# A change to a kernel

A Trainium2 kernel in raw Bass. Each change is traced through the code before it is run; then its result is given, and at the end why.

## The inputs

From the reference program:

~~~python
D_MODEL = 1024
BATCH = 1
SEQ = 512
DEPTH = 1
CONV_CH = D_MODEL
CONV_WIDTH = 31
HEAD_DIM = 64
N_Q_HEADS = D_MODEL // HEAD_DIM
N_KV_HEADS = N_Q_HEADS // 8
GROUP = N_Q_HEADS // N_KV_HEADS
WINDOW = 128
ROT_DIM = HEAD_DIM // 4
ROPE_THETA = 500000.0
W_CONV_COLS = 2 * CONV_CH
W_Q_COLS = N_Q_HEADS * HEAD_DIM
W_KV_COLS = N_KV_HEADS * HEAD_DIM
W_GATE_COLS = 2 * D_MODEL
IN_COLS = W_CONV_COLS + W_Q_COLS + 2 * W_KV_COLS + W_GATE_COLS
N_EXPERTS = 32
TOP_K = 4
D_EXPERT = D_MODEL
SWIGLU_LIMIT = 7.0
SWIGLU_ALPHA = 1.702
EXPERT_BLOCK = 128
RMS_EPS = 1e-5
LN_EPS = 1e-5
kernel_name = "hybrid_conformer_swa_sink_moe_block"
F32 = jnp.float32
_drawn_inputs = setup_inputs
def setup_inputs(seed: int = 0) -> dict:
    key = jax.random.key(seed)
    ks = jax.random.split(key, 20)
    L, D, C, E, F = DEPTH, D_MODEL, CONV_CH, N_EXPERTS, D_EXPERT
    nrm = lambda k, shape, fan: jax.random.normal(k, shape, F32) * (fan ** -0.5)
    x = jax.random.normal(ks[0], (BATCH, SEQ, D), F32)
    positions = jnp.broadcast_to(jnp.arange(SEQ, dtype=jnp.int32), (BATCH, SEQ))
    return {
        "x": x,
        "positions": positions,
        "g_mix_norm": 1.0 + 0.02 * jax.random.normal(ks[1], (L, D), F32),
        "w_in": nrm(ks[2], (L, D, IN_COLS), D),
        "w_dw": nrm(ks[3], (L, CONV_WIDTH, C), CONV_WIDTH),
        "b_dw": 0.01 * jax.random.normal(ks[4], (L, C), F32),
        "g_conv_ln": 1.0 + 0.02 * jax.random.normal(ks[5], (L, C), F32),
        "b_conv_ln": 0.01 * jax.random.normal(ks[6], (L, C), F32),
        "w_conv_out": nrm(ks[7], (L, C, D), C),
        "attn_sinks": 0.5 * jax.random.normal(ks[8], (L, N_Q_HEADS), F32),
        "w_attn_out": nrm(ks[9], (L, N_Q_HEADS * HEAD_DIM, D), N_Q_HEADS * HEAD_DIM),
        "w_out": nrm(ks[10], (L, D, D), D),
        "g_ffn_norm": 1.0 + 0.02 * jax.random.normal(ks[11], (L, D), F32),
        "w_router": nrm(ks[12], (L, D, E), D),
        "b_router": 0.01 * jax.random.normal(ks[13], (L, E), F32),
        "w_mlp1": nrm(ks[14], (L, E, D, 2 * F), D),
        "b_mlp1": 0.01 * jax.random.normal(ks[15], (L, E, 2 * F), F32),
        "w_mlp2": nrm(ks[16], (L, E, F, D), F),
        "b_mlp2": 0.01 * jax.random.normal(ks[17], (L, E, D), F32),
        "g_final": 1.0 + 0.02 * jax.random.normal(ks[18], (D,), F32),
    }
def setup_inputs(seed=0):
    import zlib
    import numpy as np
    out = dict(_drawn_inputs(seed))
    spreads = {}
    factors = {'b_conv_ln': 2.803, 'attn_sinks': 5.901, 'b_mlp1': 8.0, 'b_mlp2': 8.0, 'g_final': 2.906}
    for name, (base, spread) in spreads.items():
        noise = np.random.default_rng([zlib.crc32(name.encode()), seed]).standard_normal(out[name].shape)
        drawn = base * np.exp(spread * noise) if base else spread * noise
        out[name] = __import__('jax').numpy.asarray(drawn.astype(out[name].dtype))
    for name, factor in factors.items():
        out[name] = (out[name] * factor).astype(out[name].dtype)
    return out
~~~

## The kernel

This version passes the check below. Parts that the changes do not touch are left out, as marked.

~~~python
from contextlib import ExitStack
import numpy as np
import concourse.bass as bass
from concourse import mybir
F32 = mybir.dt.float32
F32R = mybir.dt.float32r
BF16 = mybir.dt.bfloat16
I32 = mybir.dt.int32
ALU = mybir.AluOpType
ACT = mybir.ActivationFunctionType
AX = mybir.AxisListType
P = 128
D = 1024
SEQ = 512
TT = SEQ // P
KB = D // P
TAPS = 31
HALO = TAPS - 1
CW = SEQ + HALO
HEADS = 16
KV = 2
HD = 64
WIN = 128
SCALE = HD ** -0.5
EPS = 1e-5
E = 32
# ... lines 27 to 30 left out
FC = 256
LIMIT = 7.0
ALPHA = 1.702
# ... lines 34 to 40 stand in the diff
def used(n):
    return n + 1 if isinstance(n, int) and n < SKIP else n
def loads(n):
    return n // NSLOT + 1 - (n > SKIP and n % NSLOT == SKIP % NSLOT)
def upper(t, n):
    return (t.hi_early if n < C_COUT else t.hi_late)[(used(n) - 1) % 2]
K_ID, K_MEAN, K_ONE, K_ROT, K_MASK = 0, 128, 256, 384, 512
# ... lines 48 to 53 left out
K_W = K_E + E
B_TRI, B_ONE, B_SLOT = 0, 128, 256
HOT = NG * P + CAP
B_TOK = B_SLOT + HOT
B_W = B_TOK + TT * 3
V_DW, V_BDW, V_GLN, V_BLN, V_GMIX, V_BR = 0, 248, 256, 264, 272, 280
# ... lines 60 to 70 left out
class Chain:
    def __init__(self, eng, sem):
        self.eng, self.sem, self.n = eng, sem, 0
    def add(self, ins):
        ins.then_inc(self.sem, 1)
        self.n += 1
    def sync(self, back=0, base=0):
        self.eng.wait_ge(self.sem, base + self.n - back)
    def link(self, ins, base=0):
        self.add(ins)
        self.sync(0, base)
def at(ap3, i):
    return ap3[:, bass.ds(i, 1), :].rearrange("p a n -> p (a n)")
def halves(ap, n):
    return ap.rearrange("p (a n) -> p a n", n=n)
# ... lines 86 to 88 left out
def dense_half(nc, t):
    bank = t.bank
    ident = t.kf[:, K_ID:K_ID + P]
    eps = t.eps[:, 0:1]
    with nc.Block() as block:
        @block.sync
        def _(sp):
            sp.dma_start(t.kf[:, :], t.d_kf).then_inc(t.s_const, 16)
            for q in range(4):
                sp.dma_start(t.xT[:, 2 * q:2 * q + 2, :], t.d_xT[:, 2 * q:2 * q + 2, :]).then_inc(t.s_xT[q], 16)
            for s in range(NSLOT):
                sp.dma_start(t.wring[:, s, :], t.d_dense[s]).then_inc(t.s_w[s], 16)
            with sp.Fori(1, C_KV // NSLOT) as r:
                for s in range(NSLOT):
                    sp.wait_ge(t.s_prod, (r - 1) * NSLOT + s + 1)
                    sp.dma_start(t.wring[:, s, :], t.d_dense[bass.ds(r * NSLOT + s, 1)].rearrange("a p n -> (a p) n")).then_inc(t.s_w[s], 16)
            for n in range(C_KV, C_GATE + NSLOT):
                if n != SKIP:
                    if n - NSLOT != SKIP:
                        sp.wait_ge(t.s_prod, used(n - NSLOT))
                    sp.dma_start(t.wring[:, n % NSLOT, :], t.d_dense[n]).then_inc(t.s_w[n % NSLOT], 16)
            with sp.Fori(C_GATE // NSLOT + 1, N_CHUNK // NSLOT) as r:
                for s in range(NSLOT):
                    sp.wait_ge(t.s_prod, (r - 1) * NSLOT + s)
                    sp.dma_start(t.wring[:, s, :], t.d_dense[bass.ds(r * NSLOT + s, 1)].rearrange("a p n -> (a p) n")).then_inc(t.s_w[s], 16)
            sp.wait_ge(t.s_prod, used(C_WOUT - 1))
# ... lines 115 to 120 left out
            sp.wait_ge(t.s_prod, used(N_CHUNK - 1))
            for k in range(KB - 2, KB):
                sp.dma_start(t.w1[:, k, :], t.d_w1[0, k * P:(k + 1) * P, :]).then_inc(t.s_w1[k], 16)
# ... lines 124 to 134 stand in the diff
            pool.memset(t.cT[:, :, 0:HALO], 0.0).then_inc(t.s_zero, 1)
            pool.memset(t.kT[:, :, 0:WIN], 0.0).then_inc(t.s_zero, 1)
            pool.memset(t.v[:, 0, :], 0.0).then_inc(t.s_zero, 1)
            def zero_rows():
# ... lines 139 to 141 left out
                pool.dma_start(t.d_acc[SEQ:SEQ + P, :], t.zrow[:, :]).then_inc(t.s_scat, 48)
# ... lines 143 to 145 left out
            def rest(x, hi, lo, k, count):
                pool.wait_ge(t.s_hi, count)
                pool.tensor_tensor(lo[:, k, :], x[:, k, :], hi[:, k, :].bitcast(F32), ALU.subtract).then_inc(t.s_lo, 1)
            for n in range(2):
                weight_rest(n, upper(t, n), n + 1)
# ... lines 151 to 153 left out
            for n in range(2, NSLOT):
                weight_rest(n, upper(t, n), n + 1)
            with pool.Fori(1, C_KV // NSLOT) as r:
                for s in range(NSLOT):
                    weight_rest(s, upper(t, s), r * NSLOT + s + 1)
# ... lines 159 to 164 stand in the diff
                weight_rest(n % NSLOT, upper(t, n), used(n))
            for k in range(KB):
                n = C_AOUT + 2 + k
                weight_rest(n % NSLOT, upper(t, n), used(n))
                rest(t.mix, t.mix_hi, t.mix_lo, k, 2 * KB + k + 1)
            for n in range(C_WOUT + 2, N_CHUNK):
                weight_rest(n % NSLOT, upper(t, n), used(n))
        @block.scalar
        def _(act):
            act.dma_start(t.kb32[:, :], t.d_kb).then_inc(t.s_const, 16)
            act.dma_start(t.chan[:, :], t.d_chan).then_inc(t.s_const, 16)
# ... lines 176 to 178 left out
            def weight_upper(slot, hi, loaded):
                act.wait_ge(t.s_w[slot], loaded)
                act.activation(hi, t.wring[:, slot, :], ACT.Copy).then_inc(t.s_whi, 1)
            for k in range(0, KB, 2):
                act.wait_ge(t.s_xT[k // 2], 16)
                act.activation(t.uT[:, k, :], t.xT[:, k, :], ACT.Square).then_inc(t.s_sq, 1)
# ... lines 185 to 188 left out
            act.activation(t.rstd[:, :], bank[7][:, :], ACT.Sqrt, bias=eps).then_inc(t.s_root, 1)
            for k in range(KB):
                act.wait_ge(t.s_uT, k + 1)
                act.activation(t.u_hi[:, k, :], t.uT[:, k, :], ACT.Copy).then_inc(t.s_hi, 1)
            act.wait_ge(t.s_ang, 2)
            act.activation(t.sin[:, :], t.ang[:, :], ACT.Sin).then_inc(t.s_rope, 1)
            act.activation(t.cos[:, :], t.cos[:, :], ACT.Sin, bias=t.kf[:, K_HALFPI:K_HALFPI + 1], scale=-1.0).then_inc(t.s_rope, 1)
            with act.Fori(0, C_Q // NSLOT) as r:
                for s in range(NSLOT):
                    act.wait_ge(t.s_prod, r * 4 + s + 1)
                    if s % 2 == 0:
                        act.activation(t.cT[:, bass.ds(r * 2 + s // 2, 1), HALO:CW].rearrange("p a n -> p (a n)"), bank[s][:, :], ACT.Copy).then_inc(t.s_evac, 1)
                    else:
                        act.activation(at(t.gates, r * 2 + s // 2 + KB), bank[s][:, :], ACT.Sigmoid).then_inc(t.s_evac, 1)
                    weight_upper((s + 2) % 4, upper(t, s), (r + (s + 2) // 4) * 16 + 16)
            with act.Fori(0, KB // NSLOT) as r:
                for s in range(NSLOT):
                    act.wait_ge(t.s_prod, r * 4 + s + C_Q + 1)
                    act.activation(at(t.qT, r * 4 + s), bank[s][:, :], ACT.Copy).then_inc(t.s_evac, 1)
                    weight_upper((s + 2) % 4, upper(t, s), (r + C_Q // 4 + (s + 2) // 4) * 16 + 16)
            for n, out in ((C_KV, t.kT[:, 0, WIN:]), (C_KV + 1, t.kT[:, 1, WIN:]), (C_KV + 2, t.vT[:, :])):
                act.wait_ge(t.s_prod, n + 1)
                act.activation(out, bank[n % NSLOT][:, :], ACT.Copy).then_inc(t.s_evac, 1)
                m = n + 2 if n + 2 < SKIP else n + 3
                weight_upper(m % NSLOT, upper(t, m), 16 * loads(m))
            for n in range(C_GATE, C_COUT):
                i = n - C_GATE
                act.wait_ge(t.s_prod, used(n))
                if i >= KB:
                    act.wait_ge(t.s_gated, i - KB + 1)
                act.activation(t.gates[:, i, :], bank[n % NSLOT][:, :], ACT.Sigmoid).then_inc(t.s_evac, 1)
                if n + 2 < C_COUT:
                    weight_upper((n + 2) % NSLOT, upper(t, n + 2), 16 * loads(n + 2))
                if i == 0:
                    act.wait_ge(t.s_vt, 1)
                    act.activation(t.v[:, 1:, :], halves(bank[4][:, :], P), ACT.Copy).then_inc(t.s_v, 1)
                for k in range(4 * (i - I_MEAN), 4 * (i - I_MEAN) + 4) if i in (I_MEAN, I_MEAN + 1) else ():
                    act.wait_ge(t.s_cent, k + 1)
                    act.activation(t.xT[:, k, :], t.cv[:, k, :], ACT.Square).then_inc(t.s_lnsq, 1)
# ... lines 228 to 243 stand in the diff
                    act.activation(t.sm[:, u % 2, x, :], t.sm[:, u % 2, x, :], ACT.Exp, bias=t.negm[:, u, x:x + 1],
# ... lines 245 to 253 stand in the diff
                act.wait_ge(t.s_pv, u + 1)
                act.activation(heads_of(t.o_hi, u), halves(bank[6][:, 0:2 * WIN], WIN), ACT.Copy).then_inc(t.s_eo, 1)
                if u + 2 < NU:
                    exponentials(u + 2)
                if u % 2 == 0:
                    n = C_COUT + u // 2 + 1
                    if u:
                        act.wait_ge(t.s_prod, used(n - 2))
                    weight_upper(n % NSLOT, upper(t, n), 16 * loads(n))
            n = C_AOUT + 1
            act.wait_ge(t.s_prod, used(n - 2))
            weight_upper(n % NSLOT, upper(t, n), 16 * loads(n))
            act.wait_ge(t.s_pt, 2 * NU)
            act.dma_start(t.gffn[:, :], t.d_gffn.partition_broadcast(P)).then_inc(t.s_late, 16)
            act.dma_start(t.b2[:, :], t.d_b2).then_inc(t.s_late, 16)
            act.dma_start(t.b1all[:, :], t.d_b1).then_inc(t.s_late, 16)
            for n in range(C_AOUT + 2, N_CHUNK):
                act.wait_ge(t.s_prod, used(n - 2))
                weight_upper(n % NSLOT, upper(t, n), 16 * loads(n))
                k = n - C_AOUT - 2
# ... lines 274 to 286 stand in the diff
            act.wait_ge(t.s_top, 1)
            for j in range(TT):
                act.activation(t.gexp[:, j, :], t.logits[:, j, :], ACT.Exp, bias=t.nv1[:, j:j + 1]).then_inc(t.s_gexp, 1)
        @block.tensor
        def _(pe):
# ... lines 292 to 295 left out
            def product(out, s, hi, count, rhs_hi, rhs_lo, ks=range(KB), ready=False):
                pe.wait_ge(t.s_wlo, count)
                for k in ks:
                    if ready:
                        pe.wait_ge(t.s_lo, k + 1)
                    mm = parts(out, hi[:, k * P:(k + 1) * P], t.wlo[:, s, k * P:(k + 1) * P], rhs_hi[:, k, :], rhs_lo[:, k, :], k == 0, k == KB - 1)
                if KB - 1 in ks:
                    mm.then_inc(t.s_prod, 1)
# ... lines 304 to 310 left out
            with pe.Fori(1, C_KV // NSLOT) as r:
                for s in range(NSLOT):
                    pe.wait_ge(t.s_evac, r * 4 + s - 3)
                    product(bank[s][:, :], s, upper(t, s), r * 4 + s + 1, t.u_hi, t.u_lo)
            for n in range(C_KV, SKIP):
                pe.wait_ge(t.s_evac, n - 3)
                product(bank[n % NSLOT][:, :], n % NSLOT, upper(t, n), used(n), t.u_hi, t.u_lo)
            for n in range(C_GATE, C_COUT):
                s, i = n % NSLOT, n - C_GATE
                if i == I_MEAN:
                    pe.wait_ge(t.s_conv, KB)
                    for k in range(KB):
                        mm = pe.matmul(bank[6][:, :], t.kf[:, K_MEAN:K_MEAN + P], t.cv[:, k, :], start=(k == 0), stop=(k == KB - 1))
                    mm.then_inc(t.s_stat, 1)
                if i == I_VAR:
                    for k in range(KB):
                        pe.wait_ge(t.s_lnsq, k + 1)
                        mm = pe.matmul(bank[7][:, :], t.kf[:, K_MEAN:K_MEAN + P], t.xT[:, k, :], start=(k == 0), stop=(k == KB - 1))
                    mm.then_inc(t.s_stat, 1)
                pe.wait_ge(t.s_evac, n - 3 if n < C_GATE + 3 else n - NSLOT)
                product(bank[s][:, :], s, upper(t, n), used(n), t.u_hi, t.u_lo)
                if i == 0:
                    pe.wait_ge(t.s_evac, SKIP)
                    for j in range(TT):
# ... lines 335 to 341 stand in the diff
                        else:
                            pe.wait_ge(t.s_v, 1)
                        pe.matmul(bank[4 + j % 2][:, :], t.kf[:, K_ROT:K_ROT + P], src, start=True, stop=True).then_inc(t.s_swap, 1)
            def scores(u):
                hp, blk, kv = (u // 8) * 4 + (u % 2) * 2, (u // 2) % 4, u // 8
                if u == 0:
                    pe.wait_ge(t.s_evac, C_COUT - 1)
                    pe.wait_ge(t.s_rot, KB + KV)
# ... lines 350 to 352 left out
                for x in range(2):
                    for half in range(2):
                        rows = slice(half * HD, half * HD + HD)
                        mm = pe.matmul(bank[2 * (u % 2) + half][:, x * 2 * WIN:(x + 1) * 2 * WIN], t.qT[rows, hp + x, blk * WIN:(blk + 1) * WIN],
                                       t.kT[rows, kv, blk * WIN:(blk + 2) * WIN], start=True, stop=True)
# ... lines 358 to 364 stand in the diff
                        mm = pe.transpose(bank[4 + kt][:, x * P:(x + 1) * P], t.sm[:, u % 2, x, kt * P:(kt + 1) * P], ident)
                    mm.then_inc(t.s_pt, 1)
            def values(u):
# ... lines 368 to 372 left out
                for half in range(2):
                    for kt in range(2):
                        mm = pe.matmul(bank[6][half * HD:(half + 1) * HD, 0:2 * WIN], t.v[:, blk + kt, kv * HD:(kv + 1) * HD],
                                       t.pT[:, kt, 2 * half:2 * half + 2, :], start=(kt == 0), stop=(kt == 1))
                mm.then_inc(t.s_pv, 1)
# ... lines 378 to 390 stand in the diff
                if u:
                    values(u)
            pe.wait_ge(t.s_masked, 2 * NU)
            pe.wait_ge(t.s_olo, NU)
            for n in range(C_AOUT, C_WOUT):
                if n >= C_AOUT + NSLOT:
                    pe.wait_ge(t.s_merge, KB + n - C_AOUT - NSLOT + 1)
                product(bank[n % NSLOT][:, :], n % NSLOT, upper(t, n), used(n), t.o_hi, t.o_lo)
            pe.wait_ge(t.s_merge, 2 * KB)
            for k in range(KB):
                n = C_WOUT + k
                pe.wait_ge(t.s_wlo, used(n))
                pe.wait_ge(t.s_lo, 2 * KB + k + 1)
                for j in range(TT):
                    for c in range(2):
# ... lines 406 to 411 stand in the diff
                if j == 0:
                    pe.wait_ge(t.s_h, 2 * TT)
                if j >= 2:
                    pe.wait_ge(t.s_eut0, j - 1)
                    pe.wait_ge(t.s_eut1, j - 1)
                for c in range(2):
                    for x in range(4):
                        k = 4 * c + x
                        mm = pe.transpose(bank[2 * (j % 2) + c][:, x * P:(x + 1) * P], t.u2[:, j, k * P:(k + 1) * P], ident)
# ... lines 421 to 423 left out
            for k in range(KB):
                for j in range(TT):
                    mm = pe.matmul(bank[4][E * j:E * (j + 1), 0:P], t.wr[:, k * E:(k + 1) * E], t.u2T[:, k, j * P:(j + 1) * P],
# ... lines 427 to 429 left out
            pe.transpose(bank[5][:, 0:P], t.lT[:, :], ident).then_inc(t.s_route, 1)
            pe.wait_ge(t.s_sel, 1)
            selb = t.selb[:, :, :]
            pe.matmul(halves(bank[6][:, 0:TT * E], E), t.kb[:, B_TRI:B_TRI + P], selb, start=True, stop=False)
            for j in range(TT - 1):
                for i in range(j + 1, TT):
                    mm = pe.matmul(bank[6][:, i * E:(i + 1) * E], t.kb[:, B_ONE:B_ONE + P], t.selb[:, j, :], start=False, stop=(j == TT - 2))
            mm.then_inc(t.s_route, 1)
            for j in range(TT):
                mm = pe.matmul(bank[7][:, 0:E], t.kb[:, B_ONE:B_ONE + P], t.selb[:, j, :], start=(j == 0), stop=(j == TT - 1))
# ... lines 440 to 445 stand in the diff
        def _(dve):
            step = Chain(dve, t.s_dve)
            dve.memset(t.eps[:, :], EPS).then_inc(t.s_eps, 1)
            for k in range(1, KB, 2):
                dve.wait_ge(t.s_xT[k // 2], 16)
                dve.tensor_tensor(t.uT[:, k, :], t.xT[:, k, :], t.xT[:, k, :], ALU.mult).then_inc(t.s_sqodd, 1)
            dve.wait_ge(t.s_const, 16 * 6)
            dve.wait_ge(t.s_root, 1)
            step.link(dve.reciprocal(t.rstd[:, :], t.rstd[:, :]))
            for k in range(KB):
                dve.scalar_tensor_tensor(t.uT[:, k, :], t.xT[:, k, :], t.chan[:, V_GMIX + k:V_GMIX + k + 1], t.rstd[:, :],
                                         ALU.mult, ALU.mult).then_inc(t.s_uT, 1)
            step.link(dve.tensor_copy(t.kb[:, :], t.kb32[:, :]))
            step.link(dve.tensor_copy(t.ang[:, :], t.pos_i[:, :]))
            step.link(dve.tensor_scalar(t.ang[:, :], t.ang[:, :], t.kf[:, K_FREQ:K_FREQ + 1], None, ALU.mult))
            step.link(dve.tensor_scalar(t.cos[:, :], t.ang[:, :], 1.0 / TWO_PI, ROUND, ALU.mult, ALU.add))
            step.link(dve.tensor_scalar(t.cos[:, :], t.cos[:, :], ROUND, None, ALU.subtract))
# ... lines 463 to 465 left out
            dve.tensor_scalar(t.cos[:, :], t.ang[:, :], -1.0, None, ALU.mult).then_inc(t.s_ang, 1)
            dve.wait_ge(t.s_ang, 1)
            dve.tensor_tensor(t.cos[:, :], t.cos[:, :], t.ang[:, :], ALU.max).then_inc(t.s_ang, 1)
            dve.wait_ge(t.s_zero, 1)
            with dve.Fori(0, KB) as i:
# ... lines 471 to 477 left out
                dve.wait_ge(t.s_evac, i * 2 + 2)
                conv.link(dve.tensor_tensor(tap(HALO), tap(HALO), at(t.gates, i + KB), ALU.mult), base)
                conv.add(dve.tensor_scalar(row, tap(0), weight(0), t.chan[:, bass.ds(i + V_BDW, 1)], ALU.mult, ALU.add))
                conv.add(dve.tensor_scalar(t.odd[:, :], tap(1), weight(1), None, ALU.mult))
                for k in range(2, TAPS):
                    acc = t.odd[:, :] if k % 2 else row
# ... lines 484 to 487 left out
                dve.tensor_tensor(row, row, t.odd[:, :], ALU.add).then_inc(t.s_conv, 1)
# ... lines 489 to 491 left out
            for k in range(KB):
                dve.tensor_tensor(t.cv[:, k, :], t.cv[:, k, :], bank[6][:, :], ALU.subtract).then_inc(t.s_cent, 1)
            dve.wait_ge(t.s_rope, 2)
            dve.wait_ge(t.s_evac, C_KV + KV)
# ... lines 496 to 504 stand in the diff
                    dve.wait_ge(t.s_root, 2)
# ... lines 506 to 518 stand in the diff
                dve.wait_ge(t.s_score, u + 1)
                if u == 0:
                    dve.wait_ge(t.s_prod, used(C_COUT - 1))
                if u >= 2:
                    dve.wait_ge(t.s_pt, 2 * (u - 1))
                for half in range(2):
                    dve.tensor_tensor(t.sm[:, u % 2, 2 * half:2 * half + 2, :], halves(bank[2 * (u % 2) + half][:, :], 2 * WIN), mask,
# ... lines 526 to 532 left out
            def output_rest(u):
                dve.wait_ge(t.s_eo, u + 1)
                dve.tensor_tensor(heads_of(t.o_lo, u), halves(bank[6][:, 0:2 * WIN], WIN), heads_of(t.o_hi, u).bitcast(F32), ALU.subtract).then_inc(t.s_olo, 1)
            def gate_conv(k):
                dve.wait_ge(t.s_prod, used(C_COUT + k))
                dve.tensor_tensor(t.mix[:, k, :], bank[7][:, :], t.gates[:, k, :], ALU.mult).then_inc(t.s_merge, 1)
            def probabilities(u):
                dve.wait_ge(t.s_exp, 5 * (u + 1))
                step.link(dve.tensor_tensor(t.rsum[:, u, :], t.rsum[:, u, :], t.esink[:, u, :], ALU.add))
                step.link(dve.reciprocal(t.rsum[:, u, :], t.rsum[:, u, :]))
                for x in range(4):
                    step.add(dve.tensor_scalar(t.sm[:, u % 2, x, :], t.sm[:, u % 2, x, :], t.rsum[:, u, x:x + 1], None, ALU.mult))
# ... lines 545 to 554 stand in the diff
                if u + 2 < NU:
                    masked(u + 2)
                if u + 1 < NU:
# ... lines 558 to 562 left out
            for k in range(KB):
                dve.wait_ge(t.s_prod, used(C_AOUT + k))
                step.link(dve.tensor_tensor(t.odd[:, :], bank[(C_AOUT + k) % NSLOT][:, :], t.gates[:, KB + k, :], ALU.mult))
# ... lines 566 to 581 stand in the diff
            dve.wait_ge(t.s_route, 1)
            dve.tensor_scalar(t.lT[:, :], bank[4][:, 0:P], t.chan[:, V_BR:V_BR + 1], None, ALU.add).then_inc(t.s_lt, 1)
            dve.wait_ge(t.s_route, 2)
            step.link(dve.tensor_copy(t.logits[:, :, :], halves(bank[5][:, 0:P], E)))
# ... lines 586 to 588 left out
            dve.tensor_scalar(t.nv1[:, :].unsqueeze(2), t.top[:, :, 0:1], -1.0, None, ALU.mult).then_inc(t.s_top, 1)
            v4 = t.top[:, :, TOPK - 1:TOPK].to_broadcast([P, TT, E])
# ... lines 591 to 594 left out
            for j in range(TT):
                step.add(dve.tensor_tensor_scan(t.rank[:, j, :], t.kf[:, K_ONE:K_ONE + E], t.tie[:, j, :], 0.0, ALU.mult, ALU.add))
            step.sync()
            step.link(dve.tensor_tensor(t.rank[:, :, :], t.rank[:, :, :], t.room[:, :].unsqueeze(2).to_broadcast([P, TT, E]), ALU.is_le))
# ... lines 599 to 605 left out
            dve.tensor_tensor(t.gate[:, :, :], t.gate[:, :, :], t.room[:, :].unsqueeze(2).to_broadcast([P, TT, E]), ALU.mult).then_inc(t.s_gate, 1)
# ... lines 607 to 622 left out
            step.link(dve.tensor_scalar(own, own, float(E - 1), pnum, ALU.min, ALU.subtract))
            step.link(dve.tensor_tensor(own, own, isx, ALU.mult))
            step.add(dve.tensor_scalar(t.listcol[:, 0:1], own, pnum, None, ALU.add))
# ... lines 626 to 628 left out
            step.link(dve.tensor_scalar(isx, pnum, t.run[:, E - 1:E], float(E), ALU.subtract, ALU.is_ge))
            step.link(dve.scalar_tensor_tensor(extra, isx, NOWHERE, extra, ALU.mult, ALU.add))
            step.link(dve.tensor_scalar(before, t.run[:, E - 1:E], 0.5, (E + 1) / 2 - 0.25, ALU.mult, ALU.add))
            step.link(dve.tensor_scalar(before, before, ROUND, None, ALU.add))
            step.link(dve.tensor_scalar(before, before, ROUND, None, ALU.subtract))
            step.add(dve.tensor_copy(t.listcol[:, 1:2], before))
            step.link(dve.tensor_scalar(own, own, pnum, None, ALU.add))
            step.link(dve.tensor_scalar(t.below[:, :], t.kf[:, K_E:K_E + E], own, None, ALU.is_equal))
            step.link(dve.tensor_tensor(t.below[:, :], t.below[:, :], t.cnt[:, :], ALU.mult))
            step.link(dve.tensor_reduce(own, t.below[:, :], AX.X, ALU.add))
            step.link(dve.tensor_tensor(own, own, extra, ALU.subtract))
# ... lines 640 to 645 stand in the diff
            dve.wait_ge(t.s_route, 5)
            step.add(dve.tensor_copy(t.gT[:, :], bank[5][:, P:2 * P]))
            step.link(dve.tensor_copy(t.bring[:, :, :, 3], t.gate[:, :, :]))
# ... lines 649 to 655 left out
def mixture(nc, t):
    bank = t.bank
    ident = t.kf[:, K_ID:K_ID + P]
    PT, PX, PY = (5, 0, 1), (3, 4), (6, 7)
# ... lines 660 to 668 stand in the diff
            def load_w1(i, e):
                for k in range(KB):
                    sp.wait_ge(t.s_w1used, i * KB + k + 1)
                    sp.dma_start(t.w1[:, k, :], t.d_w1[bass.ds(e, 1), k * P:(k + 1) * P, :].rearrange("a p n -> (a p) n")).then_inc(t.s_w1[k], 16)
            def load_w2(j, e, side):
                sp.dma_start(t.w2p[:, side, j, :, :],
                             t.d_w2[bass.ds(e, 1), j * FC:(j + 1) * FC, :].rearrange("e (a p) n -> p (e a) n", p=P)).then_inc(t.s_w2[j], 16)
# ... lines 676 to 695 left out
        def _(pool):
            n = pair_count(pool) * 2
            def gather():
                pool.indirect_dma_start(out=t.xg[:, :], out_offset=None, in_=t.d_u2, in_offset=bass.IndirectOffsetOnAxis(ap=t.gidx[:, 0:1], axis=0)).then_inc(t.s_gather, 16)
# ... lines 700 to 702 left out
            with pool.Fori(0, n) as i:
# ... lines 704 to 707 left out
                for g in range(NG):
# ... lines 709 to 711 left out
                    pool.indirect_dma_start(out=t.d_acc4, out_offset=bass.IndirectOffsetOnAxis(ap=t.sidx[:, g:g + 1], axis=0), in_=t.ysb[:, g, :],
                                            in_offset=None, compute_op=ALU.add).then_inc(t.s_scat, 16)
            pool.wait_ge(t.s_gather, n * 16 + 16)
            pool.wait_ge(t.s_scat, n * 48 + 48)
        @block.scalar
        def _(act):
            n = pair_count(act) * 2
            def turn(i):
                act.wait_ge(t.s_xt, i * 2 + 1)
                act.activation(t.xe[:, 0:4, :], halves(bank[PX[0]][:, 0:4 * CAP], CAP), ACT.Copy).then_inc(t.s_xe, 1)
            turn(0)
            with act.Fori(0, n) as i:
                act.wait_ge(t.s_spread, i + 1)
                act.wait_ge(t.s_hfree, i * NG + NG)
                for half in range(2):
                    act.activation(t.b1[:, half * FC:(half + 1) * FC], bank[PY[half]][:, FC:], ACT.Copy).then_inc(t.s_b1, 1)
                for g in range(NG):
                    act.wait_ge(t.s_glu, i * NG + g + 1)
                    act.activation(t.sig[:, g, :], t.hb[:, g, 0:FC], ACT.Sigmoid, scale=ALPHA).then_inc(t.s_sig, 1)
                turn(i + 1)
                act.wait_ge(t.s_scat, i * 48 + 48)
                for g in range(NG):
# ... lines 734 to 737 left out
                    act.activation(t.ysb[:, g, :], bank[PY[g % 2]][:, 0:FC], ACT.Copy, scale=t.sgate[:, bass.ds(i * NG + g, 1)]).then_inc(t.s_ysb, 1)
        @block.tensor
        def _(pe):
# ... lines 741 to 832 left out
            for j in range(TT):
                for c in range(2):
# ... lines 835 to 837 left out
                    pe.matmul(bank[PB[x % len(PB)]][:, :], t.gT[E * j:E * (j + 1), :], t.b2[E * j:E * (j + 1), c * SEQ:(c + 1) * SEQ],
                              start=True, stop=True, tile_position=(E * j, 0)).then_inc(t.s_bias, 1)
            turn(0)
            pe.wait_ge(t.s_acc, 2 * TT)
            with pe.Fori(0, pairs) as r:
                for side in range(2):
                    i = r * 2 + side
# ... lines 845 to 851 stand in the diff
                        work(i, NG - 1, side)
        @block.vector
        def _(dve):
# ... lines 855 to 858 left out
            def find(i, chain, base):
                e = expert_of(dve, i)
                for j in range(TT):
                    ins = dve.tensor_scalar(t.hot[:, j, :], t.kb[:, B_SLOT:B_SLOT + HOT], t.first[:, bass.ds(i, 1)],
                                            t.place[:, j, bass.ds(e, 1)], ALU.add, ALU.is_equal)
# ... lines 864 to 882 left out
            def pick(i):
                e = expert_of(dve, i)
                dve.tensor_copy(halves(t.pick[:, :], G), t.kf[:, bass.ds(e * 4 + K_ID, 4)].unsqueeze(2).to_broadcast([P, 4, G])).then_inc(t.s_pick, 1)
            def turn(i):
                dve.wait_ge(t.s_xt, i * 2 + 2)
                dve.tensor_copy(t.xe[:, 4:8, :], halves(bank[PX[1]][:, 0:4 * CAP], CAP)).then_inc(t.s_xe, 1)
# ... lines 889 to 904 left out
            def turned(i, g):
                dve.wait_ge(t.s_at, i * NG + g + 1)
                dve.tensor_copy(t.aT[:, g, :, :], halves(bank[PT[g]][:, 0:2 * P], P)).then_inc(t.s_ae, 1)
# ... lines 908 to 918 left out
            with dve.Fori(0, n) as i:
# ... lines 920 to 925 left out
                dve.wait_ge(t.s_scat, i * 48 + 48)
                dve.tensor_copy(t.sidx[:, :], t.srow[:, bass.ds(i * NG, NG)]).then_inc(t.s_sidx, 1)
# ... lines 928 to 937 left out
def finish(nc, t):
    with nc.Block() as block:
        @block.sync
        def _(sp):
# ... lines 942 to 944 left out
            for j in range(TT):
                sp.wait_ge(t.s_res, j + 1)
                sp.dma_start(t.out[j * P:(j + 1) * P, :], t.u2[:, j, :]).then_inc(t.s_out, 16)
            sp.wait_ge(t.s_out, 16 * TT)
        @block.scalar
        def _(act):
            for j in range(TT):
                act.wait_ge(t.s_hin[j], 16)
                act.activation(t.u2[:, j, :], t.h[:, j, :], ACT.Square, accum_out=t.ss[:, j:j + 1]).then_inc(t.s_fss, 1)
                act.wait_ge(t.s_fss, j + 1)
                act.activation(t.ss[:, j:j + 1], t.ss[:, j:j + 1], ACT.Sqrt, bias=t.eps[:, 0:1], scale=1.0 / D).then_inc(t.s_froot, 1)
        @block.vector
        def _(dve):
            dve.wait_ge(t.s_fin, 16)
            for j in range(TT):
                dve.wait_ge(t.s_froot, j + 1)
                dve.reciprocal(t.ss[:, j:j + 1], t.ss[:, j:j + 1]).then_inc(t.s_frec, 1)
                dve.wait_ge(t.s_frec, j + 1)
                dve.scalar_tensor_tensor(t.u2[:, j, :], t.h[:, j, :], t.ss[:, j:j + 1], t.gfin[:, :], ALU.mult, ALU.mult).then_inc(t.s_res, 1)
def build(nc, io):
    with ExitStack() as ctx:
# ... lines 966 to 982 left out
        def sb(name, shape, dt=F32):
            return ctx.enter_context(nc.sbuf_tensor(name, shape, dt))
        def rounded(name, shape):
            tensor = sb(name, shape)
            place = nc.sbuf_base - 4 * shape[1]
            return tensor, nc.alloc_sbuf_tensor_at(name + "_r", tuple(shape), F32R, offset=place)
        def sem(name):
            return ctx.enter_context(nc.semaphore(name))
        def sems(name, n):
            return [sem(f"{name}_{i}") for i in range(n)]
# ... lines 993 to 999 stand in the diff
        t.qT = halves(big[:, 0:4096], SEQ)
        t.gates = halves(big[:, 4096:12288], SEQ)
        t.cT = halves(big[:, 12288:12288 + KB * CW], CW)
        t.cv = halves(big[:, 16640:20736], SEQ)
        t.kT = halves(big[:, 20736:22016], SEQ + WIN)
        t.v = halves(big[:, 22016:22656], P)
        t.vT = big[:, 22656:23168]
        t.cv_hi = t.mix_hi = halves(big_r[:, 12288:16384], SEQ)
        t.cv_lo = halves(big_r[:, 16640:20736], SEQ)
        xT, xT_r = rounded("xT", [P, 4096])
        t.xT = halves(xT[:, :], SEQ)
        t.u2 = halves(xT[:, :], D)
        t.o_lo = halves(xT_r[:, :], SEQ)
        uT, uT_r = rounded("uT", [P, 4096])
        t.uT = halves(uT[:, :], SEQ)
        t.h = halves(uT[:, :], D)
# ... lines 1016 to 1023 left out
        t.xe = halves(ring[:, 1024:1792], CAP)
        t.hb = halves(ring[:, 1792:3328], 2 * FC)
        t.sig = halves(ring[:, 3328:4096], FC)
        t.gfin = ring[:, 0:1024]
        mix, mix_r = rounded("mix", [P, 4096])
        t.mix = t.u2T = halves(mix[:, :], SEQ)
        t.u_hi = t.mix_lo = halves(mix_r[:, :], SEQ)
        t.a = halves(mix[:, 0:768], FC)
        t.aT = mix[:, 768:1536].rearrange("p (g x n) -> p g x n", g=NG, x=2)
        t.ysb = halves(mix[:, 1536:2304], FC)
        t.hot = halves(mix[:, 2304:2304 + TT * HOT // 2].bitcast(BF16), HOT)
        sm, sm_r = rounded("sm", [P, 2048])
        t.sm = sm[:, :].rearrange("p (u x n) -> p u x n", u=2, x=4)
        t.gffn, t.b2 = sm[:, 0:1024], sm[:, 1024:2048]
        t.hi_early = (sm_r[:, 0:1024], sm_r[:, 1024:2048])
# ... lines 1039 to 1047 stand in the diff
        t.sinks, t.wr, t.eps = sb("sinks_sb", [P, HEADS]), sb("wr", [P, KB * E]), sb("eps", [P, 1])
        t.negm, t.rsum, t.esink, t.mx = (sb(x, [P, NU, 4]) for x in ("negm", "rsum", "esink", "mx"))
        t.ss, t.nv1, t.room = (sb(x, [P, TT]) for x in ("ss", "nv1", "room"))
        t.lT, t.gT, t.diag, t.first = (sb(x, [P, P]) for x in ("lT", "gT", "diag", "first"))
        t.pick = t.lT
        t.logits, t.sel, t.tie, t.rank, t.gexp, t.gate, t.place = (
# ... lines 1054 to 1060 stand in the diff
        t.bank = [ctx.enter_context(nc.psum_tensor(f"bank{i}", [P, 512], F32)) for i in range(8)]
        t.s_const = sem("s_const")
        t.s_sq = sem("s_sq")
# ... lines 1064 to 1067 left out
        t.s_hi = sem("s_hi")
        t.s_lo = sem("s_lo")
# ... lines 1070 to 1074 left out
        t.s_root = sem("s_root")
        t.s_ang = sem("s_ang")
        t.s_rope = sem("s_rope")
        t.s_prod = sem("s_prod")
        t.s_evac = sem("s_evac")
# ... lines 1080 to 1082 left out
        t.s_lns = sem("s_lns")
        t.s_ln = sem("s_ln")
        t.s_max = sem("s_max")
        t.s_exp = sem("s_exp")
        t.s_pt = sem("s_pt")
# ... lines 1088 to 1091 left out
        t.s_late = sem("s_late")
        t.s_h = sem("s_h")
        t.s_ss = sem("s_ss")
# ... lines 1095 to 1100 left out
        t.s_rot = sem("s_rot")
# ... lines 1102 to 1107 left out
        t.s_u2 = sem("s_u2")
# ... lines 1109 to 1119 left out
        t.s_tap = sem("s_tap")
        t.s_zero = sem("s_zero")
        t.s_scat = sem("s_scat")
# ... lines 1123 to 1130 stand in the diff
        t.s_gather = sem("s_gather")
        t.s_gidx = sem("s_gidx")
        t.s_xt = sem("s_xt")
# ... lines 1134 to 1202 left out
def lay_out(a):
# ... lines 1204 to 1218 left out
    chan = np.concatenate([w_dw] + [by_channel(a[x][0]) for x in ("b_dw", "g_conv_ln", "b_conv_ln", "g_mix_norm")] + [router_bias], 1)
# ... lines 1220 to 1240 left out
~~~

## The check

Each version is built for the chip and then run in the instruction-level simulator with its race detector on. The run must end, and the outputs must be finite and agree with the reference within bounds. A version can fail by a data race, a semaphore race, a deadlock, NaN or inf, wrong values, a read of memory that it has not written, or a refusal by the build. The simulator fills memory that was never written with NaN and refuses most reads of bytes that still belong to an earlier tile. The race detector takes semaphore waits and drains, with what follows from them, as order. Queue order serves between TensorE's matmuls and transposes, except in the row-tile case below; on another engine it does not order a compute instruction's write after an earlier compute instruction's read, whatever the distance. It also counts as data races, when nothing orders them, two engines on one PSUM bank and 32-partition quadrant, reads included; two matmuls from different row tiles of one tiling mode into one bank and quadrant; and two Pool instructions in which different Q7 cores both read or both write the same 16 partitions, the cores being counted from each operand's start partition. A wait on an engine's compute instruction covers its earlier compute instructions. Most reads of SBUF or PSUM bytes last written under another tensor's name are refused, padding included.

## Change 1, to the kernel above

~~~diff
--- before.py
+++ after.py
@@ -34,7 +34,7 @@
 MORE = (SEQ * TOPK) // CAP
 NSLOT = 4
 LIST = 3
-I_MEAN, I_VAR = 11, 14
+I_MEAN, I_VAR = 10, 12
 NU = 16
 C_CONV, C_Q, C_KV, C_GATE, C_COUT, C_AOUT, C_WOUT, N_CHUNK = 0, 16, 24, 28, 44, 52, 60, 68
 SKIP = 27
@@ -124,11 +124,6 @@
             for j in range(TT):
                 sp.wait_ge(t.s_u2, j + 1)
                 sp.dma_start(t.d_u2[j * P:(j + 1) * P, :], t.u2[:, j, :]).then_inc(t.s_u2out, 16)
-            sp.wait_ge(t.s_list, 1)
-            sp.dma_start(t.d_list, t.listcol[:, :]).then_inc(t.s_listout, 16)
-            sp.wait_ge(t.s_listout, 16)
-            sp.dma_start(t.lists[:, :], t.d_list.rearrange("p c -> (p c)").unsqueeze(0)).then_inc(t.s_listin, 16)
-            sp.wait_ge(t.s_listin, 16)
             sp.wait_ge(t.s_u2out, 16 * TT)
         @block.gpsimd
         def _(pool):
@@ -159,6 +154,15 @@
             for n in range(C_KV, C_COUT):
                 if n != SKIP:
                     weight_rest(n % NSLOT, upper(t, n), used(n))
+                i = n - C_GATE - I_MEAN - 1
+                for j in range(2 * i, 2 * i + 2) if 0 <= i < 5 else ():
+                    x = t.qT[:, j, :] if j < KB else t.kT[:, j - KB, WIN:]
+                    if j == 0:
+                        pool.wait_ge(t.s_evac, C_KV + KV)
+                        pool.wait_ge(t.s_scat, 48)
+                    if j >= 2:
+                        pool.wait_ge(t.s_rot, j - 1)
+                    pool.tensor_tensor(t.xcos[:, j % 2, :], x, t.cos[:, :], ALU.mult).then_inc(t.s_xcos, 1)
             for k in range(KB):
                 rest(t.cv, t.cv_hi, t.cv_lo, k, KB + k + 1)
             for n in range(C_COUT, C_AOUT + 2):
@@ -228,16 +232,13 @@
                 if i == I_VAR:
                     act.wait_ge(t.s_stat, 3)
                     act.activation(t.rstd[:, :], bank[7][:, :], ACT.Sqrt, bias=eps).then_inc(t.s_root, 1)
-                for k in range(KB) if i == I_VAR + 1 else ():
+                for k in range(4 * (i - I_VAR - 1), 4 * (i - I_VAR - 1) + 4) if i in (I_VAR + 1, I_VAR + 2) else ():
                     act.wait_ge(t.s_lnt, k + 1)
                     act.activation(t.xT[:, k, :], t.cv[:, k, :], ACT.Sigmoid, bias=t.chan[:, V_BLN + k:V_BLN + k + 1],
                                    scale=t.chan[:, V_GLN + k:V_GLN + k + 1]).then_inc(t.s_lns, 1)
-            for k in range(KB):
-                act.wait_ge(t.s_ln, k + 1)
-                act.activation(t.cv_hi[:, k, :], t.cv[:, k, :], ACT.Copy).then_inc(t.s_hi, 1)
-            act.wait_ge(t.s_rot, KB + KV)
-            act.wait_ge(t.s_scat, 48)
-            weight_upper(C_COUT % NSLOT, upper(t, C_COUT), 16 * loads(C_COUT))
+                    act.wait_ge(t.s_lns, k + 1)
+                    act.activation(t.cv[:, k, :], t.cv[:, k, :], ACT.Identity, bias=t.chan[:, V_BLN + k:V_BLN + k + 1],
+                                   scale=t.chan[:, V_GLN + k:V_GLN + k + 1]).then_inc(t.s_lna, 1)
             def exponentials(u):
                 act.wait_ge(t.s_max, u + 1)
                 for x in range(4):
@@ -245,9 +246,15 @@
                                    scale=SCALE, accum_out=t.rsum[:, u, x:x + 1]).then_inc(t.s_exp, 1)
                 act.activation(t.esink[:, u, :], t.esink[:, u, :], ACT.Exp).then_inc(t.s_exp, 1)
             exponentials(0)
+            for k in range(KB):
+                act.wait_ge(t.s_ln, k + 1)
+                act.activation(t.cv_hi[:, k, :], t.cv[:, k, :], ACT.Copy).then_inc(t.s_hi, 1)
+            act.wait_ge(t.s_rot, KB + KV)
+            act.wait_ge(t.s_scat, 48)
+            weight_upper(C_COUT % NSLOT, upper(t, C_COUT), 16 * loads(C_COUT))
             exponentials(1)
             for u in range(NU):
-                act.wait_ge(t.s_pt, 2 * u + 1)
+                act.wait_ge(t.s_pt, 2 * u + 2)
                 if u:
                     act.wait_ge(t.s_pv, u)
                 act.activation(t.pT[:, 0, :, :], halves(bank[4][:, :], P), ACT.Copy).then_inc(t.s_ept0, 1)
@@ -274,13 +281,14 @@
                 if k < KB:
                     act.wait_ge(t.s_merge, KB + k + 1)
                     act.activation(t.mix_hi[:, k, :], t.mix[:, k, :], ACT.Copy).then_inc(t.s_hi, 1)
+            act.activation(t.nv1[:, 0:1], t.eps[:, 0:1], ACT.Sqrt).then_inc(t.s_root, 1)
             for j in range(TT):
                 act.wait_ge(t.s_h, 2 * j + 2)
                 if j:
                     act.wait_ge(t.s_ss, j)
-                act.activation(t.junk[:, :], t.h[:, j, :], ACT.Square, accum_out=t.ss[:, j:j + 1]).then_inc(t.s_ss, 1)
-            act.wait_ge(t.s_ss, TT)
-            act.activation(t.ss[:, :], t.ss[:, :], ACT.Sqrt, bias=eps, scale=1.0 / D).then_inc(t.s_root, 1)
+                act.activation(t.u2[:, j, :], t.h[:, j, :], ACT.Square, accum_out=t.ss[:, j:j + 1]).then_inc(t.s_ss, 1)
+                act.wait_ge(t.s_ss, j + 1)
+                act.activation(t.ss[:, j:j + 1], t.ss[:, j:j + 1], ACT.Sqrt, bias=eps, scale=1.0 / D).then_inc(t.s_root, 1)
             for j in range(TT):
                 act.wait_ge(t.s_ut, 2 * j + 1)
                 act.activation(t.u2T[:, 0:4, j * P:(j + 1) * P], halves(bank[2 * (j % 2)][:, :], P), ACT.Copy).then_inc(t.s_eut0, 1)
@@ -335,7 +343,7 @@
                         mm = pe.transpose(bank[4][:, j * P:(j + 1) * P], t.vT[:, j * P:(j + 1) * P], ident)
                     mm.then_inc(t.s_vt, 1)
                 if i >= I_MEAN:
-                    for j in range(2 * (i - I_MEAN), 2 * (i - I_MEAN) + 2):
+                    for j in range(2 * (i - I_MEAN), min(2 * (i - I_MEAN) + 2, KB + KV)):
                         src = t.qT[:, j, :] if j < KB else t.kT[:, j - KB, WIN:]
                         if j >= 2:
                             pe.wait_ge(t.s_rot, j - 1)
@@ -358,7 +366,7 @@
                 mm.then_inc(t.s_score, 1)
             def turn_probs(u):
                 pe.wait_ge(t.s_prob, u + 1)
-                for kt in range(2):
+                for kt in (1, 0):
                     if u:
                         pe.wait_ge((t.s_ept0, t.s_ept1)[kt], u)
                     for x in range(4):
@@ -378,13 +386,14 @@
             scores(0)
             scores(1)
             for u in range(NU):
-                turn_probs(u)
                 if u + 2 < NU:
                     scores(u + 2)
+                turn_probs(u)
                 n = C_COUT + u // 2
                 if u == 0:
                     values(0)
-                    pe.wait_ge(t.s_lo, 2 * KB)
+                if u < 2:
+                    pe.wait_ge(t.s_lo, KB + 4 * u + 4)
                 elif u % 2 == 0:
                     pe.wait_ge(t.s_merge, u // 2)
                 product(bank[7][:, :], n % NSLOT, upper(t, n), used(n), t.cv_hi, t.cv_lo, ks=range(u % 2 * 4, u % 2 * 4 + 4))
@@ -406,6 +415,8 @@
                         tok, col = slice(j * P, (j + 1) * P), slice(c * SEQ, (c + 1) * SEQ)
                         mm = parts(bank[2 * j + c][:, :], t.mix_hi[:, k, tok], t.mix_lo[:, k, tok], upper(t, n)[:, col], t.wlo[:, n % NSLOT, col],
                                    k == 0, k == KB - 1)
+                    if k == KB - 1 and j < TT - 1:
+                        mm.then_inc(t.s_rows, 1)
                 mm.then_inc(t.s_prod, 1)
             for j in range(TT):
                 pe.wait_ge(t.s_u2, j + 1)
@@ -440,6 +451,10 @@
             mm.then_inc(t.s_route, 1)
             pe.wait_ge(t.s_gate, 1)
             pe.transpose(bank[5][:, P:2 * P], t.gate[:, :, :].rearrange("p a n -> p (a n)"), ident).then_inc(t.s_route, 1)
+            pe.wait_ge(t.s_list, 1)
+            for c in range(LIST):
+                mm = pe.matmul(bank[7][0:1, c * P:(c + 1) * P], t.listcol[:, c:c + 1], ident, start=True, stop=True)
+            mm.then_inc(t.s_listrow, 1)
             pe.wait_ge(t.s_diag, 1)
             pe.matmul(bank[4][:, 0:P], t.kf[:, K_ONE:K_ONE + P], t.diag[:, :], start=True, stop=True).then_inc(t.s_first, 1)
         @block.vector
@@ -496,9 +511,9 @@
             for i in range(KB + KV):
                 x = t.qT[:, i, :] if i < KB else t.kT[:, i - KB, WIN:]
                 dve.wait_ge(t.s_swap, i + 1)
-                step.add(dve.tensor_tensor(x, x, t.cos[:, :], ALU.mult))
                 step.link(dve.tensor_tensor(t.odd[:, :], bank[4 + i % 2][:, :], t.sin[:, :], ALU.mult))
-                dve.tensor_tensor(x, x, t.odd[:, :], ALU.add).then_inc(t.s_rot, 1)
+                dve.wait_ge(t.s_xcos, i + 1)
+                dve.tensor_tensor(x, t.xcos[:, i % 2, :], t.odd[:, :], ALU.add).then_inc(t.s_rot, 1)
                 dve.wait_ge(t.s_rot, i + 1)
                 if i == 2 * (I_VAR - I_MEAN) - 1:
                     dve.wait_ge(t.s_cent, KB)
@@ -506,13 +521,6 @@
                     step.link(dve.reciprocal(t.rstd[:, :], t.rstd[:, :]))
                     for k in range(KB):
                         dve.tensor_tensor(t.cv[:, k, :], t.cv[:, k, :], t.rstd[:, :], ALU.mult).then_inc(t.s_lnt, 1)
-            for k in range(KB):
-                dve.wait_ge(t.s_lns, k + 1)
-                step.add(dve.tensor_scalar(t.cv[:, k, :], t.cv[:, k, :], t.chan[:, V_GLN + k:V_GLN + k + 1],
-                                           t.chan[:, V_BLN + k:V_BLN + k + 1], ALU.mult, ALU.add))
-            for k in range(KB):
-                step.sync(KB - 1 - k)
-                dve.tensor_tensor(t.cv[:, k, :], t.cv[:, k, :], t.xT[:, k, :], ALU.mult).then_inc(t.s_ln, 1)
             def masked(u):
                 blk = (u // 2) % 4
                 mask = t.kf[:, K_MASK + 256 * (blk == 0):K_MASK + 256 * (blk == 0) + 256].unsqueeze(1).to_broadcast([P, 2, 2 * WIN])
@@ -545,10 +553,13 @@
                 step.sync()
                 dve.sem_inc(t.s_prob, 1)
             masked(0)
+            for k in range(KB):
+                dve.wait_ge(t.s_lna, k + 1)
+                dve.tensor_tensor(t.cv[:, k, :], t.cv[:, k, :], t.xT[:, k, :], ALU.mult).then_inc(t.s_ln, 1)
             masked(1)
             probabilities(0)
             for u in range(NU):
-                dve.wait_ge(t.s_pt, 2 * u + 2)
+                dve.wait_ge(t.s_pt, 2 * u + 1)
                 if u:
                     dve.wait_ge(t.s_pv, u)
                 dve.tensor_copy(t.pT[:, 1, :, :], halves(bank[5][:, :], P)).then_inc(t.s_ept1, 1)
@@ -566,16 +577,25 @@
                 dve.tensor_tensor(t.mix[:, k, :], t.mix[:, k, :], t.odd[:, :], ALU.add).then_inc(t.s_merge, 1)
                 dve.wait_ge(t.s_merge, KB + k + 1)
             dve.wait_ge(t.s_x, 16)
-            dve.wait_ge(t.s_prod, used(N_CHUNK - 1))
-            for j in range(TT):
+            def residual(j):
+                if j < TT - 1:
+                    dve.wait_ge(t.s_rows, j + 1)
+                else:
+                    dve.wait_ge(t.s_prod, used(N_CHUNK - 1))
                 for c in range(2):
                     dve.tensor_tensor(t.h[:, j, c * SEQ:(c + 1) * SEQ], t.h[:, j, c * SEQ:(c + 1) * SEQ], bank[2 * j + c][:, :], ALU.add).then_inc(t.s_h, 1)
+            def normed(j):
+                dve.wait_ge(t.s_root, 4 + j)
+                step.link(dve.reciprocal(t.ss[:, j:j + 1], t.ss[:, j:j + 1]))
+                dve.scalar_tensor_tensor(t.u2[:, j, :], t.h[:, j, :], t.ss[:, j:j + 1], t.gffn[:, :], ALU.mult, ALU.mult).then_inc(t.s_u2, 1)
+            dve.wait_ge(t.s_late, 48)
+            for j in range(TT):
+                residual(j)
+                if j:
+                    dve.wait_ge(t.s_h, 2 * j)
+                    normed(j - 1)
             dve.wait_ge(t.s_h, 2 * TT)
-            dve.wait_ge(t.s_late, 48)
-            dve.wait_ge(t.s_root, 3)
-            step.link(dve.reciprocal(t.ss[:, :], t.ss[:, :]))
-            for j in range(TT):
-                dve.scalar_tensor_tensor(t.u2[:, j, :], t.h[:, j, :], t.ss[:, j:j + 1], t.gffn[:, :], ALU.mult, ALU.mult).then_inc(t.s_u2, 1)
+            normed(TT - 1)
             for j in range(TT):
                 dve.wait_ge(t.s_ut, 2 * j + 2)
                 dve.tensor_copy(t.u2T[:, 4:8, j * P:(j + 1) * P], halves(bank[2 * (j % 2) + 1][:, :], P)).then_inc(t.s_eut1, 1)
@@ -640,6 +660,8 @@
             step.link(dve.tensor_scalar(t.listcol[:, 2:3], own, 0.0, None, ALU.max))
             dve.sem_inc(t.s_list, 1)
             dve.tensor_scalar(t.diag[:, :], ident, extra, None, ALU.mult).then_inc(t.s_diag, 1)
+            dve.wait_ge(t.s_listrow, 1)
+            step.link(dve.tensor_copy(t.lists[:, :], bank[7][0:1, 0:LIST * P]))
             for j in range(TT):
                 step.add(dve.tensor_copy(t.bring[:, j, :, 0:3], t.kb[:, B_TOK + 3 * j:B_TOK + 3 * j + 3].unsqueeze(1).to_broadcast([P, E, 3])))
             dve.wait_ge(t.s_gate, 1)
@@ -660,9 +682,9 @@
     PB = (0, 1, 6, 7)
     with nc.Block() as block:
         def expert_of(eng, i):
-            return eng.value_load(t.lists[0:1, bass.ds(i * LIST, 1)], min_val=0, max_val=E - 1)
+            return eng.value_load(t.lists[0:1, bass.ds(i, 1)], min_val=0, max_val=E - 1)
         def pair_count(eng):
-            return eng.value_load(t.lists[0:1, 1:2], min_val=E // 2, max_val=(E + MORE + 1) // 2)
+            return eng.value_load(t.lists[0:1, P:P + 1], min_val=E // 2, max_val=(E + MORE + 1) // 2)
         @block.sync
         def _(sp):
             pairs = pair_count(sp)
@@ -845,7 +867,7 @@
                     pe.wait_ge(t.s_xe, i * 2 + 2)
                     pe.wait_ge(t.s_hfree, i * NG + NG)
                     pe.wait_ge(t.s_ae, i * NG + 1)
-                    tokens = pe.value_load(t.lists[0:1, bass.ds(i * LIST + 2, 1)], min_val=0, max_val=SEQ)
+                    tokens = pe.value_load(t.lists[0:1, bass.ds(i + 2 * P, 1)], min_val=0, max_val=SEQ)
                     with pe.If(tokens > (NG - 1) * G):
                         work(i, NG, side)
                     with pe.Else():
@@ -993,7 +1015,6 @@
         t.d_acc = nc.dram_tensor("acc", (SEQ + P, D), F32, kind="Internal").ap()
         t.d_acc4 = t.d_acc.rearrange("r (c n) -> (r c) n", n=FC)
         t.d_u2 = nc.dram_tensor("u2_rows", (SEQ, D), F32, kind="Internal").ap()
-        t.d_list = nc.dram_tensor("block_list", (P, LIST), I32, kind="Internal").ap()
         big, big_r = rounded("big", [P, 24576])
         t.w1 = big[:, 0:16384].rearrange("p (k n) -> p k n", k=KB)
         w2_place = nc.sbuf_base - 4 * 8192
@@ -1039,9 +1060,10 @@
         pT = sb("pT", [P, 1024])
         t.pT, t.b1all = pT[:, :].rearrange("p (k x n) -> p k x n", k=2, x=4), pT[:, 0:2 * FC]
         rope, rope_r = rounded("rope", [P, 1024])
-        t.sin, t.cos, t.junk, t.kb32 = rope[:, 0:512], rope[:, 512:1024], rope[:, :], rope[:, 0:B_W]
+        t.sin, t.cos, t.kb32 = rope[:, 0:512], rope[:, 512:1024], rope[:, 0:B_W]
         angles, angles_r = rounded("angles", [P, 1024])
         t.ang, t.pos_i, t.zrow = angles[:, 0:512], angles[:, 512:1024].bitcast(I32), angles[:, :]
+        t.xcos = halves(angles[:, :], 512)
         t.hi_late = (rope_r[:, :], angles_r[:, :])
         t.rstd, t.odd, t.b1 = (sb(x, [P, 512]) for x in ("rstd", "odd", "b1"))
         t.kf, t.kb, t.chan = sb("kf", [P, K_W]), sb("kb", [P, B_W], BF16), sb("chan", [P, V_W])
@@ -1054,7 +1076,7 @@
             sb(x, [P, TT, E]) for x in ("logits", "sel", "tie", "rank", "gexp", "gate", "place"))
         t.selb, t.top = sb("selb", [P, TT, E], BF16), sb("top", [P, TT, 8])
         t.cnt, t.more, t.run, t.below = (sb(x, [P, E]) for x in ("cnt", "more", "run", "below"))
-        t.tmp, t.listcol, t.lists = sb("tmp", [P, 4]), sb("listcol", [P, LIST], I32), sb("lists", [1, LIST * P], I32)
+        t.tmp, t.listcol, t.lists = sb("tmp", [P, 4]), sb("listcol", [P, LIST]), sb("lists", [1, LIST * P], I32)
         t.bring = sb("bring", [P, TT, E, 6], BF16)
         t.slot, t.rowf, t.gidx, t.sidx = sb("slot", [P, NG, 6]), sb("rowf", [CAP, 3]), sb("gidx", [CAP, 1], I32), sb("sidx", [P, NG], I32)
         t.srow, t.sgate = sb("srow", [P, NG * 64]), sb("sgate", [P, NG * 64])
@@ -1123,8 +1145,10 @@
         t.s_x = sem("s_x")
         t.s_u2out = sem("s_u2out")
         t.s_list = sem("s_list")
-        t.s_listout = sem("s_listout")
-        t.s_listin = sem("s_listin")
+        t.s_listrow = sem("s_listrow")
+        t.s_rows = sem("s_rows")
+        t.s_xcos = sem("s_xcos")
+        t.s_lna = sem("s_lna")
         t.s_accout = sem("s_accout")
         t.s_w1used = sem("s_w1used")
         t.s_w2used = sem("s_w2used")
~~~

### Trace

1. Hunks in order.
- `I_MEAN, I_VAR` go from 11, 14 to 10, 12.
- SP loses the listcol to DRAM to `lists` round trip, and with it `s_listout` and `s_listin`.
- Pool gains ten products `xcos[j % 2] = x * cos` in chunks 39..43 (`s_xcos`).
- ACT splits the layer-norm sigmoids over two chunks, adds an in-place Identity on `cv` (`s_lna`), moves the `cv_hi` copies behind `exponentials(0)`, and waits `2 * u + 2` on `s_pt`.
- ACT adds a dummy Sqrt into `nv1`, squares into `u2` instead of `junk`, and takes a Sqrt per row block.
- PE clamps the swap range, turns `kt` as (1, 0), issues `scores(u + 2)` before `turn_probs(u)`, splits the `s_lo` wait, adds `s_rows`, and adds three matmuls into bank 7 row 0 (`s_listrow`).
- DVE reads `xcos`, multiplies `cv` after `masked(0)`, waits `2 * u + 1`, interleaves `residual` and `normed`, and copies bank 7 to `lists`.
- Mixture indices become `i`, `P`, `i + 2 * P`.
- `listcol` becomes F32. `xcos` aliases `angles`. Four semaphores come, two go.

2. Pool trips. `i = n - 39`, so n = 39 gives j = 0, 1 and n = 43 gives j = 8, 9: ten products for `KB + KV` = 10 rotations. Is `cos` finished when Pool reads it? Pool waits `s_evac` 26. ACT issues both Sin instructions ahead of every evacuation, and a wait on an engine's compute instruction covers its earlier compute instructions. That wait also covers ACT's read of `ang` and, through `s_ang`, DVE's reads of `pos_i`. The zero-row DMA reads `angles` as `zrow`; `pool.wait_ge(t.s_scat, 48)` closes that reuse.

3. Reuse of `xcos[j % 2]`: j = 2 waits `s_rot` 1, so rotation 0 has read slot 0; j = 9 waits 8, so rotation 7 has read slot 1. DVE overwrites x only after `s_xcos` i + 1 (Pool has read x) and `s_swap` i + 1 (PE has read x). Who takes `angles` next? `used(44) - 1` = 43 is odd, so chunk 44 writes `angles_r`, behind `act.wait_ge(t.s_rot, KB + KV)`. Chunk 45 takes `rope_r`, later on the same engine. Both Pool operands are in SBUF, all 128 partitions.

4. Can Pool, PE, DVE and ACT wait in a ring? PE swaps j = 0, 1 after product 38. After product 39 it swaps 2, 3, needing `s_rot` 1 and 2, hence `xcos` 0 and 1, which Pool makes right after `weight_rest(39)`; ACT gives that upper part at n = 37. Product 40 needs `weight_rest(40)`, which follows j = 0, 1 only. DVE at rotation 3 (`2 * (12 - 10) - 1`) waits `s_root` 2. It has already raised `s_rot` to 4. ACT's Sqrt at n = 40 needs `s_stat` 3 and product 40; PE needs `s_lnsq` 8, given by ACT at n = 38 and 39 after `s_cent`. Nothing in that path needs rotation 4.
At n = 41 ACT issues `weight_upper(43)` before waiting for `s_lnt`, so Pool's last chunk is fed. Swaps 8, 9 come at PE's i = 14, needing `s_rot` 7 and 8 from Pool's j = 6, 7 in chunk 42. At i = 15 the range is (10, 10), empty. The ring does not close.

5. Layer norm on ACT. k = 0..3 at i = 13 and 4..7 at i = 14. Sigmoid overwrites `xT`, whose squares PE read before `s_stat` 3, which ACT awaited. `act.wait_ge(t.s_lns, k + 1)` orders the read of `cv` before the Identity rewrites it. Scale and bias are [P, 1] operands as for the Sigmoid. The arithmetic equals the removed multiply and add. DVE then waits `s_lna` k + 1, which covers both results.

6. Moved `cv_hi` copies: `exponentials(0)` needs `s_max` from `masked(0)`, which needs `scores(0)`, and that needs `s_evac` 43 and ten rotations. DVE issues the eight `s_ln` products after `masked(0)` without needing ACT again, so ACT's copies run, then chunk 44, then `exponentials(1)` after `masked(1)`. DVE later writes `o_lo` over `xT`; does that write race with its own read in the `s_ln` products? `output_rest` waits `s_eo`, and ACT passed `s_ln` 8 before that, so the read is ordered.

7. Transposes. With `kt in (1, 0)`, count 2u + 1 means bank 5 and 2u + 2 means bank 4. DVE reads bank 5 at `2 * u + 1`; ACT reads bank 4 at `2 * u + 2`. For u = 0 these are 1 and 2, for u = 15 31 and 32. PE rewrites each after its own `s_ept`. `masked(u)` still waits 2(u − 1), both turns of u − 2. `scores(2)` ahead of `turn_probs(0)` reuses banks 0 and 1, which `masked(0)` read; the guard stands in lines 350 to 352, left out, but `masked(0)` runs before anything that needs `turn_probs(0)`.
Product 44 waits `s_lo` 12 for k = 0..3 at u = 0 and 16 at u = 1, which match Pool's order.

8. Output rows. At k = 7, `s_rows` rises after c = 1 of j = 0, 1, 2; row block 3 raises only `s_prod`. DVE reads banks 2j and 2j + 1 while PE writes later banks, so no bank collides; PE's matmuls complete in order. PE reuses banks 0..3 only after `s_h` 8.
`s_root`: 1 and 2 earlier, 3 the dummy, 4 + j per block; `normed(j)` waits `4 + j`. ACT squares block j after `s_h` 2j + 2, and DVE waits `s_h` 2j before `normed(j - 1)`, so both see h. `normed` overwrites ACT's squares in `u2` only after the later Sqrt. Old `o_lo` bytes under `u2` were last read by PE in the attention output, far ahead of `s_rows`. DVE's later write of `nv1` follows the root waits.

9. Block list. Is the matmul legal and complete? lhsT is [128, 1] fp32, rhs the fp32 identity, out [1, 128]; three groups lie in disjoint columns of bank 7. Each start clears bits of the bank, not data, as the Trainium skill's PSUM page says, and no group accumulates, so columns 0..383 all survive. All three `listcol` columns are written, and `s_list` rises after a linked step, so chained writes are complete. DVE's count reads of bank 7 precede that too.
Order: PE waits `s_gate`, `s_list`, then `s_diag`; DVE raises all three before waiting `s_listrow`. No cycle. `tensor_copy` reads F32 PSUM and writes I32 SBUF, legal for VectorE; the integers are small, so exact.

10. Indices: column c of entry i now sits at c * P + i, so expert i, count at 128, tokens at i + 256; the row holds 384. All three printed readers changed. The copy is linked before DVE's block ends, and mixture is a later block. Removed waits on `s_listin` have no printed user left. `listcol` keeps its bytes, so space does not grow.

11. Weighing: no printed line leaves an access unordered, a count unreachable or an operand illegal. The riskiest new access is Pool's `xcos` over `angles` beside ACT, DVE and the zero-row DMA; `pool.wait_ge(t.s_evac, C_KV + KV)`, `pool.wait_ge(t.s_scat, 48)`, `pool.wait_ge(t.s_rot, j - 1)`, `dve.wait_ge(t.s_xcos, i + 1)` and `act.wait_ge(t.s_rot, KB + KV)` close it. The left-out guard in `scores` leaves a small doubt. The forecast is a pass.

Verdict before the run: it passes the check (chance of passing: 85 in 100).

### Result

The version passed the check.

## Why change 1 passed

A near version failed with a data race:

~~~text
RaceCondition: Single-core race (core 0)
WRITE(rope) without proper synchronization with prior op READ(rope_r_56) which is PE instruction #1895, but this WRITE is only synchronized with PE instructions through #1884.
Prior Instruction I-2839 :  PE Matmult out=[dt.float32@bank5_set:[[512, 128], [1, 512]]] in=[dt.float32r@rope_r_56_set+512:[[1024, 128], [1, 512]], dt.float32r@mix_r_54_set+3840:[[4096, 128], [1, 128]]] start_tensor_calc=False stop_tensor_calc=False tile_size=(128, 128) tile_position=(0, 0) 
[cut]
~~~

From that version to this one:

~~~diff
--- before.py
+++ after.py
@@ -287,5 +287,5 @@
                 if j:
                     act.wait_ge(t.s_ss, j)
-                act.activation(t.junk[:, :], t.h[:, j, :], ACT.Square, accum_out=t.ss[:, j:j + 1]).then_inc(t.s_ss, 1)
+                act.activation(t.u2[:, j, :], t.h[:, j, :], ACT.Square, accum_out=t.ss[:, j:j + 1]).then_inc(t.s_ss, 1)
                 act.wait_ge(t.s_ss, j + 1)
                 act.activation(t.ss[:, j:j + 1], t.ss[:, j:j + 1], ACT.Sqrt, bias=eps, scale=1.0 / D).then_inc(t.s_root, 1)
@@ -1061,5 +1061,5 @@
         t.pT, t.b1all = pT[:, :].rearrange("p (k x n) -> p k x n", k=2, x=4), pT[:, 0:2 * FC]
         rope, rope_r = rounded("rope", [P, 1024])
-        t.sin, t.cos, t.junk, t.kb32 = rope[:, 0:512], rope[:, 512:1024], rope[:, :], rope[:, 0:B_W]
+        t.sin, t.cos, t.kb32 = rope[:, 0:512], rope[:, 512:1024], rope[:, 0:B_W]
         angles, angles_r = rounded("angles", [P, 1024])
         t.ang, t.pos_i, t.zrow = angles[:, 0:512], angles[:, 512:1024].bitcast(I32), angles[:, :]
~~~

The easiest place to break is the new early start on the final rows. `mm.then_inc(t.s_rows, 1)` lets DVE finish row block 0, and then ACT square it, while PE is still multiplying blocks 1 to 3 of chunk 67. Since `used(67) - 1` = 66 is even, that chunk's upper weights sit in `rope_r`.

The near version squared into `t.junk`, which was `rope[:, :]`. Its message names a write to `rope` against PE #1895. That matmul reads `rope_r` at +512 (c = 1) and `mix_r` at +3840 = 7·512 + 2·128 (k = 7, j = 2) into bank 5. The write was ordered only through #1884; likely it is the first Square, released by `s_rows` 1.

The passing line `act.activation(t.u2[:, j, :], t.h[:, j, :], ACT.Square` writes over `xT` instead. Its last PE reads before that, of `o_lo`, belong to the attention products, and PE issues and completes those before chunk 67. Before change 1 `junk` was safe, because `dve.wait_ge(t.s_prod, used(N_CHUNK - 1))` preceded every `s_h`.

The deciding rule, from the check and the message, is that ACT's write needs a semaphore chain from PE's last read of those bytes.

On a chip. No chip run of this version is shown, and a pass in the simulator leaves that open.

The trace in hindsight. Step 8 decided it: it checked that the last PE reads of `o_lo` under `u2` lie "far ahead of `s_rows`", which keeps the early squares safe. It did not ask why `junk` over `rope` had to go, although chunk 67 still occupies `rope_r`; step 11 instead named `xcos` over `angles` as the riskiest access. Step 7's guard in `scores` and step 9's "DVE's count reads of bank 7 precede that" rest on left-out lines; the run settles both for the checker only.

To carry over. When a whole-result wait is split so that an engine starts on the first rows early, check every scratch buffer that engine writes for aliases, such as a weight buffer the producer still reads for the remaining rows.
